# A change to a kernel

A Trainium2 kernel in raw Bass. Each change is traced through the code before it is run; then its result is given, and at the end why.

## The inputs

From the reference program:

~~~python
D_MODEL = 1024
BATCH = 1
SEQ = 128
DEPTH = 1
DEC_BATCH = 1
DEC_SEQ = 1024
PAST_LEN = 128
GRID_W = 64
NH = 4
DK = 128
DV = 256
D_A = NH * DV
CHUNK = 64
POOL_WINDOWS = (2, 4, 8, 16)
POOL_GROUP = 128
D_POOL = POOL_GROUP * len(POOL_WINDOWS)
D_FF = 2816
CONV_W = 3
EPS = 1e-6
IN_SIZES = (NH * DK, NH * DK, D_A, D_A, 2 * NH, 2 * NH, D_POOL, D_MODEL, D_MODEL)
IN_COLS = int(sum(IN_SIZES))
IN_SPLIT_POINTS = [int(s) for s in np.cumsum(IN_SIZES)[:-1]]
kernel_name = 'bidir_mlstm_pool_hybrid_diffusion_step'
_drawn_inputs = setup_inputs
def setup_inputs(seed: int = 0) -> dict:
    key = jax.random.key(seed)
    ks = jax.random.split(key, 32)
    nrm = lambda kk, shape, s: jax.random.normal(kk, shape, jnp.float32) * s
    gain = lambda kk, shape: 1.0 + 0.05 * jax.random.normal(kk, shape, jnp.float32)
    b_i = -1.0 + 0.1 * jax.random.normal(ks[10], (DEPTH, 2 * NH), jnp.float32)
    b_f = jnp.linspace(3.0, 6.0, 2 * NH, dtype=jnp.float32)[None, :] + 0.1 * jax.random.normal(ks[11], (DEPTH, 2 * NH), jnp.float32)
    return {
        'x_prompt': nrm(ks[0], (BATCH, SEQ, D_MODEL), 1.0),
        'x_sample': nrm(ks[1], (DEC_BATCH, DEC_SEQ, D_MODEL), 1.0),
        'state_C': nrm(ks[2], (DEC_BATCH, DEPTH, 2, NH, DK, DV), DK ** -0.5),
        'state_n': nrm(ks[3], (DEC_BATCH, DEPTH, 2, NH, DK), DK ** -0.5),
        'state_m': nrm(ks[4], (DEC_BATCH, DEPTH, 2, NH), 0.5),
        'c': nrm(ks[5], (DEC_BATCH, D_MODEL), 1.0),
        'c_ctx': nrm(ks[6], (D_MODEL,), 1.0),
        'w_ada': nrm(ks[7], (DEPTH, D_MODEL, 6 * D_MODEL), 0.5 * D_MODEL ** -0.5),
        'b_ada': nrm(ks[8], (DEPTH, 6 * D_MODEL), 0.02),
        'g_pre_mix': gain(ks[9], (DEPTH, D_MODEL)),
        'g_post_mix': gain(ks[12], (DEPTH, D_MODEL)),
        'g_pre_ffn': gain(ks[13], (DEPTH, D_MODEL)),
        'g_post_ffn': gain(ks[14], (DEPTH, D_MODEL)),
        'w_in': nrm(ks[15], (DEPTH, D_MODEL, IN_COLS), D_MODEL ** -0.5),
        'b_gates': jnp.concatenate([b_i, b_f], axis=-1),
        'g_head': gain(ks[16], (DEPTH, NH, DV)),
        'w_pool': nrm(ks[17], (DEPTH, len(POOL_WINDOWS), POOL_GROUP, POOL_GROUP), POOL_GROUP ** -0.5),
        'pool_scale': 1.0 + 0.1 * jax.random.normal(ks[18], (DEPTH, D_POOL), jnp.float32),
        'w_br_a': nrm(ks[19], (DEPTH, D_A, D_MODEL), D_A ** -0.5),
        'w_br_b': nrm(ks[20], (DEPTH, D_POOL, D_MODEL), D_POOL ** -0.5),
        'w_out': nrm(ks[21], (DEPTH, D_MODEL, D_MODEL), D_MODEL ** -0.5),
        'w_up': nrm(ks[22], (DEPTH, D_MODEL, 2 * D_FF), D_MODEL ** -0.5),
        'conv_w': nrm(ks[23], (DEPTH, CONV_W, 2 * D_FF), CONV_W ** -0.5),
        'conv_b': nrm(ks[24], (DEPTH, 2 * D_FF), 0.02),
        'w_down': nrm(ks[25], (DEPTH, D_FF, D_MODEL), D_FF ** -0.5),
    }
def setup_inputs(seed=0):
    import zlib
    import numpy as np
    out = dict(_drawn_inputs(seed))
    spreads = {}
    factors = {'state_C': 8.0,
     'state_n': 8.0,
     'state_m': 8.0,
     'g_post_mix': 3.6,
     'g_pre_ffn': 2.813,
     'g_post_ffn': 3.944,
     'g_head': 6.949,
     'conv_b': 7.567,
     'pool_scale': 2.842}
    for name, (base, spread) in spreads.items():
        noise = np.random.default_rng([zlib.crc32(name.encode()), seed]).standard_normal(out[name].shape)
        drawn = base * np.exp(spread * noise) if base else spread * noise
        out[name] = __import__('jax').numpy.asarray(drawn.astype(out[name].dtype))
    for name, factor in factors.items():
        out[name] = (out[name] * factor).astype(out[name].dtype)
    return out
~~~

## The kernel

This version passes the check below. Parts that the changes do not touch are left out, as marked.

~~~python
import numpy as np
import concourse.bass as bass
from concourse import mybir
F32 = mybir.dt.float32
F32R = mybir.dt.float32r
BF16 = mybir.dt.bfloat16
ALU = mybir.AluOpType
ACT = mybir.ActivationFunctionType
P = 128
DM = 1024
KD = DM // P
CTX = 128
LAT = 1024
T = CTX + LAT
NT = T // P
# ... lines 16 to 18 left out
NH = 4
# ... lines 20 to 51 left out
    out[:, H_MASK + P:H_MASK + 2 * P] = np.where(s >= t, 0.0, NEG)
    for g, win in enumerate(WINDOWS):
        at = H_POOL + g * (ROW + CTX)
        for cols in (ROW, CTX):
            for c in range(cols):
                lo, hi = max(c - win // 2, 0), min(c + win // 2, cols)
                out[:, at + c] = np.float32(1.0) / np.float32(hi - lo)
            at += cols
    return out
def plan():
    rest = [("o", j) for j in range(8)] + [("ga", j) for j in range(8)] + [("gb", j) for j in range(8)]
    mains = [("gates", 0), ("q", 0), ("v", 0), ("v", 1)] + [("u", g) for g in range(4)]
    mains += [("k", 0)]
    seg_start = len(mains)
# ... lines 66 to 72 stand in the diff
        mains += seg
    return mains, seg_start
def build(nc, x_prompt, x_sample, state_C, state_n, state_m, c, c_ctx, w_ada, b_ada, g_pre_mix, g_post_mix,
          g_pre_ffn, g_post_ffn, w_in, b_gates, g_head, w_pool, pool_scale, w_br_a, w_br_b, w_out, w_up,
# ... lines 77 to 83 stand in the diff
    LS = 5
    GSLOTS = 3
    SEEN = (NT - 1) // 2
    HALF = SEEN + 1
    KV_BANK = (7, 4)
    ADA0 = 16
    AG = ADA0 * P // 512
    DVE_GROUP, PE_CELLS = 2, 2
    DVE_CELLS = KD - PE_CELLS
    ADA_PARTS = (1, 2, 2, 4)
    RU = 4
    RQ = 1 + TB
    S_BR = NM
    S_YA = S_BR + 8
# ... lines 98 to 100 left out
    for s in range(RU, NM):
        if (s == RU or s >= SEG) and s - 2 not in NORM_AT and ADA0 + len(ADA_AT) < 48:
# ... lines 103 to 107 left out
    for s in range(1, NM):
# ... lines 109 to 117 left out
    def pool_steps(m):
        groups = [mains[m - 2][1]] if m >= 2 and mains[m - 2][0] == "u" and m < SEG else []
        return groups + [mains[m - 1][1]] if m == SEG - 1 else groups
    VALUE_TILES = (((0,), (1, 2), (3, 4)), ((5,), (6, 7), (8,)))
    TURN_AT = {SEG + NT * (h + 1) + (5 if h < NH - 2 else 3) + j: (h, j) for h in range(NH - 1) for j in range(2)}
    HG = 2 * (NH - 1)
# ... lines 124 to 132 left out
    for m, (kind, idx) in enumerate(mains):
# ... lines 134 to 145 left out
    for j in range(2):
        use_of[("hm", 2 * (NH - 1) + j)] = len(uses)
# ... lines 148 to 156 left out
    def unit_done_q(s):
        return main_q(s, NB - 1) + 1
    def values_q(h):
        return unit_done_q(mains.index(("v", 2 * h + 1)))
    base = [(nc.sbuf_base + 63) // 64 * 64]
    def place(name, shape, dt=F32, at=None):
        size = int(np.prod(shape[1:])) * (2 if dt == BF16 else 4)
        off = base[0] if at is None else at
        if at is None:
            base[0] += (size + 31) // 32 * 32
        return nc.alloc_sbuf_tensor_at(name, shape, dt, offset=off)
# ... lines 168 to 170 left out
    condT = place("condT", [P, 2, KD])
    coefA1 = place("coefA1", [P, KD, 2])
    coefA2 = place("coefA2", [P, KD, 2])
    coefG = place("coefG", [P, 2, 2, KD])
    stat = place("stat", [P, 4, NT])
    hstat = place("hstat", [P, 2, NT])
    den_rec = place("den_rec", [P, 8])
    HH0 = base[0]
    H_hi = place("H_hi", [P, KD, T], F32R)
    H_lo = place("H_lo", [P, KD, T], F32R)
    ring_hi = place("ring_hi", [P, RS, 1024], F32R)
    ring_lo = place("ring_lo", [P, RS, 1024], F32R)
    raw = place("raw", [P, RS, 1024])
    R = base[0]
# ... lines 185 to 191 stand in the diff
            kT[i] = kT[0]
            VT0 = base[0]
            base[0] += 4 * T
        vaug[i] = place(f"vaug{i}", [P, NT, VW])
        if i == 0:
            SC0 = base[0]
            work = [place(f"work{j}", [P, T]) for j in range(2)]
        HM1 = base[0]
        hm[i] = place(f"hm{i}", [P, NT, DV])
    stage = [place(f"stage{i}", [P, T]) for i in range(2)]
    base_of_gates = base[0]
    kw_lo = place("kw_lo", [P, 2, P], F32R)
    GE = place("GE", [P, GSLOTS, 2, 2, P])
    Pt_hi = place("Pt_hi", [P, 2, P], F32R)
    v_hi = place("v_hi", [P, 2, VP], F32R, at=VT0)
    v_lo = place("v_lo", [P, 2, DV], F32R, at=VT0 + (8 * VP + 31) // 32 * 32)
    a_tok = place("a_tok", [P, NT, 2, NH])
    en_tok = place("en_tok", [P, NT, 2, NH])
    ST0 = base[0]
    Cst = place("Cst", [P, 2, VW])
    Cctx = place("Cctx", [P, 2, VW])
    AT0 = base[0]
# ... lines 214 to 218 left out
    part_hi = place("part_hi", [P, 2, P], F32R, at=base[0] - 2048 * SEEN + 1024)
    mod_row = place("mod_row", [1, 2 * P], at=base[0] - 2048 * SEEN + 1024)
    ada_part = place("ada_part", [P, 2, P])
    part_lo = place("part_lo", [P, 2, P], F32R, at=base[0] - 1024)
    mod_rows = place("mod_rows", [2 * ROWS, P], at=base[0] - 512)
    coef_rows = place("coef_rows", [32, P], at=base[0] - 1024)
# ... lines 225 to 227 left out
    assert base[0] <= nc.sbuf_usable_end, (base[0], nc.sbuf_usable_end)
# ... lines 229 to 253 left out
    pT_hi = place("pT_hi", [P, 4, T], F32R, at=R)
    pF = place("pF", [P, 4, T], at=SC0)
    pT_lo = place("pT_lo", [P, 4, T], F32R, at=SC0)
# ... lines 257 to 330 left out
    z_gates = nc.dram_tensor("z_gates", (2, NH, NT, 2, P), F32, kind="Internal").ap()
# ... lines 332 to 337 left out
    S = nc.alloc_semaphore
# ... lines 339 to 346 left out
    done0, evac0 = S("done0"), S("evac0")
# ... lines 348 to 357 left out
    att_scores, att_cached, att_exps, att_weights = S("att_scores"), S("att_cached"), S("att_exps"), S("att_weights")
# ... lines 359 to 362 left out
    pooled_in, pooled_hi_done, pooled_lo_done = S("pooled_in"), S("pooled_hi_done"), S("pooled_lo_done")
# ... lines 364 to 395 left out
    def unit_source(s):
        if s < NM:
            kind, idx = mains[s]
# ... lines 399 to 411 left out
    def stage_order():
        out = []
        for m, (kind, idx) in enumerate(mains):
# ... lines 415 to 420 left out
        return out + [("hm", 2 * NH - 2), ("hm", 2 * NH - 1)]
# ... lines 422 to 503 left out
    for n, (what, t) in enumerate([("half", t) for t in (1, 2, 3, 4, 0, 5, 6, 7, 8)] + [("rest", t) for t in (5, 6, 7, 8)]
                                  + [("root", t) for t in (5, 6, 7, 8)]
                                  + [(what, t) for t in LAST_TILES + (0,) for what in ("rest", "root")]):
        (root_of if what == "root" else stat_of)[what, t] = n + 1
    for n, (what, t) in enumerate([("half", t) for t in (1, 2, 3, 4, 0, 5, 6, 7, 8)] + [("rest", t) for t in (5, 6, 7, 8)]
                                  + [("rest", t) for t in LAST_TILES + (0,)]):
# ... lines 510 to 526 left out
    def gate_row_tiles(r, d):
        return Gt[r][32 * d:32 * d + NH, :].rearrange("p (t s) -> p t s", s=P)
    def evac_main(act, q0, dst, scale, after_first, last=0):
        for b in range(NB):
            act.wait_ge(done0, q0 + b + 1)
            act.activation(dst[:, b * BW:(b + 1) * BW], ps[:, b, 0:BW], ACT.Copy, scale=scale).then_inc(evac0, 1)
            if b == last:
                after_first()
    def free_slot(eng, s):
        if s < RS or s in (RU + 1, RU + 2):
            return
        if s - RS < S_BR:
            eng.wait_ge(done0, unit_done_q(s - RS + (s - RS < NM and mains[s - RS][0] == "v" and mains[s - RS][1] % 2 == 0)))
# ... lines 540 to 549 left out
    def quarter_tiles(eng, done, k, before, lo=0, hi=8):
# ... lines 551 to 563 left out
    with nc.Block() as block:
        @block.sync
        def _(sp):
# ... lines 567 to 603 left out
            for n, it in enumerate(raw_items):
# ... lines 605 to 620 left out
                if it[0] == "unit" and 0 <= it[1] - SEG < NT * NH:
                    gates_load(it[1] - SEG)
# ... lines 623 to 764 left out
            sp.wait_ge(new_state_stored, 16 * 4 * NH)
            sp.wait_ge(new_m_stored, 32)
        @block.gpsimd
        def _(pool):
# ... lines 769 to 790 left out
            for h in range(NH):
# ... lines 792 to 800 left out
                if h:
                    pool.wait_ge(evac0, values_q(min(h + 1, NH - 1)))
# ... lines 803 to 811 left out
                if h == NH - 1:
                    pool.wait_ge(evac0, 3 * use_of[("hm", 2 * (NH - 2) + 1)] + 3)
                    for g in range(4):
                        pool.wait_ge(*store_of[("pool", g)])
                        pool.dma_start(pF[:, g, :], Z["pool"][g]).then_inc(pooled_in, 16)
            for w, (what, d) in enumerate(loads):
                if w == 0:
                    pool.wait_ge(att_state, 2 * (NT * NH - 1))
                if w == 1:
                    pool.wait_ge(mod_rows_stored, 16 * ROWS)
                    pool.dma_start(mod_rows[:, :], z_mod.rearrange("a (c p) -> (a c) p", p=P)).then_inc(mod_rows_in, 16)
                    pool.wait_ge(att_outputs, 2 * NT * NH)
                    pool.wait_ge(att_state, 2 * NT * NH)
                    pool.wait_ge(new_state_stored, 16 * 4 * NH)
                pool.wait_ge(*store_of[(what, d)])
                if w >= LS:
                    last, e = loads[w - LS]
                    if last == "gb":
                        pool.wait_ge(evac1, NB * (e + 1))
                    elif last in ("o", "hm"):
                        pool.wait_ge(tile_used, HEAD_ORDER.index(e) + 1)
# ... lines 833 to 897 left out
        def _(pe):
            def take0(q):
                if q >= 3:
                    pe.wait_ge(evac0, q - 2)
            def mm3(out, whi, wlo, xhi, xlo, first, last):
                pe.matmul(out, whi, xhi, start=first, stop=False)
                pe.matmul(out, whi, xlo, start=False, stop=False)
                return pe.matmul(out, wlo, xhi, start=False, stop=last)
# ... lines 906 to 936 left out
            def ada_rows(g, k0=0, k1=KD, last=KD):
                if g == 3 and k0 == 0:
                    pe.wait_ge(row_read, 2)
                for k in range(k0, k1):
                    if k % (KD // ADA_PARTS[g]) == 0:
                        pe.wait_ge(ada_part_in(g, k), 16)
                    mm = pe.matmul(ps[0:2, ROW_BANK[g], :], condT[:, :, k], adaw[:, g, k, :], start=(k == 0), stop=(k == last - 1))
                if k1 == last:
# ... lines 945 to 1004 left out
                        if b or j:
                            mm = pe.matmul(out, H_hi[:, k, tok], vg0_lo[:, k, :], start=False, stop=(k == KD - 1))
                    if b == 0 and j == 0:
                        pe.wait_ge(lo_ready, 4)
                        for k in range(KD):
                            mm = pe.matmul(out, H_hi[:, k, tok], vg0_lo[:, k, :], start=False, stop=(k == KD - 1))
                    mm.then_inc(done0, 1)
            for b in range(NB):
                q = 3 * use_of["gates"] + b
                take0(q)
                pe.wait_ge(evac0, RQ * (b + 1))
                for j in range(TB):
                    mm = pe.transpose(ps[:, b, j * P:(j + 1) * P], gate_tok[:, b * TB + j, :], ident[:, :])
                mm.then_inc(done0, 1)
# ... lines 1019 to 1026 stand in the diff
                        pe.wait_ge(att_weights, NT * (h - 1) + HALF)
                        pe.wait_ge(att_cached, SEEN * h)
                if i >= 1:
                    pe.wait_ge(att_weights, NT * h + i)
                if i >= 2:
                    pe.wait_ge(att_cached, SEEN * h + i - 1)
                for d, cx in enumerate(step_tiles(i)):
                    if i or d == 0:
                        tok = slice(cx * P, (cx + 1) * P)
                        pe.matmul(ps[:, bank, d * P:(d + 1) * P], kT[v][:, tok], qT[v][:, tok], start=True, stop=True)
                        mm = pe.transpose(ps[:, bank, (2 + d) * P:(3 + d) * P], kT[v][:, tok], ident[:, :])
                mm.then_inc(att_scores, 1)
            def attention_values(h, i, d):
                e = h * 9 + i
                cx = 0 if i == 0 else (i, NT - i)[d]
                v = h % 2
                pe.wait_ge(att_weights, e + 1)
                if i == 0 and d == 0:
                    pe.wait_ge(evac0, values_q(h))
# ... lines 1046 to 1073 left out
            def turn(one, q0):
                for b in range(NB):
                    take0(q0 + b)
                    for j in range(TB):
                        mm = one(ps[:, b, j * P:(j + 1) * P], b * TB + j)
                    mm.then_inc(done0, 1)
            def hm_turn(h, j):
                pe.wait_ge(hscaled, h + 1)
                turn(lambda o, t: pe.transpose(o, hm[h % 2][:, t, j * P:(j + 1) * P], ident[:, :]),
                     3 * use_of[("hm", 2 * h + j)])
            for m, (kind, idx) in enumerate(mains):
                seg = m - SEG
                if m in TURN_AT:
                    hm_turn(*TURN_AT[m])
# ... lines 1088 to 1094 stand in the diff
                    ada_sum(ADA0)
                pe.wait_ge(lo_ready, m + 2 if kind == "v" and idx % 2 == 0 else m + 1)
                for b in range(NB):
                    take0(q0 + b)
                    if b == 2 and m > RU and m in ADA_AT:
                        pe.wait_ge(evac0, q0 + 1)
                    if kind == "v":
                        value_product(m, idx % 2, b).then_inc(done0, 1)
                    else:
                        block_product(ps[:, b, 0:BW], m, b, KD, H_hi, H_lo).then_inc(done0, 1)
# ... lines 1105 to 1110 stand in the diff
                    if m < NM - 1:
                        attention_values(seg // NT, seg % NT, 0)
                    attention_values(seg // NT, seg % NT, 1)
                for group in pool_steps(m):
                    if group == 0:
                        pe.wait_ge(small_in, 16 * 9)
                    pe.wait_ge(group_pooled, group + 2)
                    q1 = 3 * use_of[("pool", group)]
                    for b in range(NB):
                        take0(q1 + b)
                        pe.matmul(ps[:, b, 0:BW], wpool[:, group, :], mixed[group % 2][:, b * BW:(b + 1) * BW],
                                  start=True, stop=True).then_inc(done0, 1)
                if m == SEG - 3:
                    pe.wait_ge(gate_rows_ready, 1)
# ... lines 1125 to 1129 left out
            for d in range(KD):
                s = S_BR + d
                if d == 0:
                    pe.wait_ge(pooled_lo_done, 4)
                    pe.wait_ge(att_weights, NT * NH)
                pe.wait_ge(lo_ready, s + 1)
                for b in range(NB):
                    if b == NB - 1 and d == 0:
                        pe.wait_ge(att_outputs, 2 * NT * NH)
                    if d:
                        pe.wait_ge(evac1, 3 * (d - 1) + b + 1)
                    block_product(ps[:, 3 + b, 0:BW], s, b, 4, pT_hi, pT_lo).then_inc(done1, 1)
                if d in (1, 2):
                    hm_turn(NH - 1, d - 1)
# ... lines 1144 to 1163 left out
            def out_product(t):
# ... lines 1165 to 1173 left out
                for n, k in enumerate(order):
# ... lines 1175 to 1177 left out
                    for x, w, first, last in ((H_hi, whi, True, False), (H_hi, wlo, False, False), (H_lo, whi, False, True)):
                        for hb in range(2):
                            mm = pe.matmul(ps[:, bank + hb, :], x[:, k, tok], w[:, hb * 512:(hb + 1) * 512],
                                           start=(n == 0 and first), stop=(n == KD - 1 and last))
                    if t == NT - 1 and k == KD - 1:
                        mm.then_inc(ring_read, 1)
                    if t - 2 in NORM_AFTER:
                        second_norm(NORM_AFTER.index(t - 2), n)
# ... lines 1186 to 1240 left out
            def down_mm(bank, xhi, xlo, whi, wlo, first, last):
# ... lines 1242 to 1244 left out
                return pe.matmul(out, xlo, whi, start=False, stop=last)
            def down_tile(n, t):
                p, j = down_cell(n)
                d = n % DR
                if j == 0:
# ... lines 1250 to 1255 left out
                    elif p == 2:
                        pe.wait_ge(first_copied, TILE_ORDER.index(t) + 1)
# ... lines 1258 to 1301 left out
            def first_up(half, b):
                bank, done = ((0, done0), (3, done1))[half]
                r = (S_FF + half) % RS
                if b == 0:
                    pe.wait_ge(lo_ready, S_FF + half + 1)
                    pe.wait_ge(evac2, NT) if half else pe.wait_ge(evac0, Q_FF)
# ... lines 1308 to 1330 left out
        def _(act):
# ... lines 1332 to 1336 left out
            def hi_split(s):
# ... lines 1338 to 1343 left out
                act.activation(split_of(s)[0][:, 0:w], raw[:, n % RS, 0:w], ACT.Copy).then_inc(hi_ready, 1)
            def ff_hi(j):
# ... lines 1346 to 1354 left out
                act.activation(ring_hi[:, r, :], raw[:, n0 % RS, :], ACT.Copy).then_inc(hi_ready, 1)
# ... lines 1356 to 1369 left out
            def row_copy(n):
                act.wait_ge(row_done, n + 1)
                act.activation(ada_row[:, n, :], ps[0:2, ROW_BANK[n], :], ACT.Copy).then_inc(row_read, 1)
# ... lines 1373 to 1376 left out
            act.activation(vT[:, :], ps[:, 7, 0:NV], ACT.Copy).then_inc(vec_done, 1)
# ... lines 1378 to 1396 left out
            def query_evac(b):
                act.wait_ge(done0, RQ * b + 1)
                act.activation(qT[0][:, b * BW:(b + 1) * BW], ps[:, RQ * b % 3, 0:BW], ACT.Copy, scale=QSCALE).then_inc(evac0, 1)
            def value_evac(t):
# ... lines 1401 to 1404 left out
                act.activation(vaug[0][:, t, 0:DV], ps[:, q % 3, 0:DV], ACT.Copy)
                act.activation(gate_tok[:, t, :].rearrange("p (g c) -> p g c", c=32)[:, :, 0:4],
                               ps[:, q % 3, DV:DV + 16].rearrange("p (g c) -> p g c", c=4), ACT.Copy).then_inc(evac0, 1)
            def gate_evac(b):
# ... lines 1409 to 1413 left out
                act.activation(Gt[1][0:GR, tok], ps[64:64 + GR, b, 0:BW], ACT.Identity, bias=gbias[0:GR, 1:2]).then_inc(evac0, 1)
            def value_hi(j):
                n = raw_n(2 + j)
                act.wait_ge(landed[n % RS], 16 * (n // RS + 1))
                act.activation(value_part(j, "hi"), value_part(j, "raw"), ACT.Copy).then_inc(hi_ready, 1)
# ... lines 1419 to 1446 left out
            act.wait_ge(evac0, 3 * use_of["gates"] + NB)
# ... lines 1448 to 1455 left out
            def put(item, q_end):
                w = stage_no[item]
                act.wait_ge(evac0, q_end)
                act.dma_start(Z[item[0]][item[1]], stage[w % 2][:, :]).then_inc(stored[w % 2], 16)
            def evac_copy(q0, dst, scale=None, func=ACT.Copy):
                for b in range(NB):
# ... lines 1462 to 1467 left out
                    act.activation(out, src, func, **kw_).then_inc(evac0, 1)
# ... lines 1469 to 1474 left out
                w = load_of[(what, d)]
                act.wait_ge(tile_in[w % LS], 16 * (w // LS + 1))
                act.activation(tiles[:, w % LS, :], tiles[:, w % LS, :], ACT.Sigmoid).then_inc(sigmoids_done, 1)
            def value_rounding(h, i):
                v = h % 2
                if h == 0 and i == 0:
                    act.wait_ge(g_rows_stored, 32)
                    act.activation(v_hi[:, :, DV:VP], vaug[0][:, 0:2, DV:VW].to_broadcast([P, 2, VP - DV]), ACT.Copy)
                else:
                    act.wait_ge(att_values, 2 * (h * NT + i))
                if i == 0:
                    act.wait_ge(evac0, values_q(h))
                    act.activation(v_hi[:, 0, 0:DV], vaug[v][:, 0, 0:DV], ACT.Copy).then_inc(v_rounded, 1)
                else:
# ... lines 1489 to 1494 stand in the diff
                    if t:
                        act.wait_ge(head_squares, NT * h + t)
                    out = ps[:, 7, 0:DV] if h == NH - 1 else SC[:, SEEN - 1, 0:2, :].rearrange("p a b -> p (a b)")
                    act.activation(out, hm[h % 2][:, t, :], ACT.Square,
                                   accum_out=hstat[:, 0, t:t + 1]).then_inc(head_squares, 1)
            def hm_roots(h):
                act.wait_ge(head_roots, 2 * h + 1)
                act.activation(hstat[:, 1, :], hstat[:, 0, :], ACT.Sqrt).then_inc(head_roots, 1)
            for m, (kind, idx) in enumerate(mains):
                seg = m - SEG
                if m < RU:
                    continue
                if m in TURN_AT:
                    h, j = TURN_AT[m]
# ... lines 1509 to 1511 left out
                if seg >= 0:
                    value_rounding(seg // NT, seg % NT)
# ... lines 1514 to 1516 left out
                if m in ADA_AT:
# ... lines 1518 to 1522 left out
                    else:
                        if rows_by(m) > 1:
                            act.wait_ge(mod_rows_stored, 16 * (rows_by(m) - 1))
                        act.activation(mod_row[:, :], ps[0:1, 2, 0:2 * P], ACT.Copy)
                if m == SEG - 2:
                    act.wait_ge(gate_rows_ready, 1)
                    link(act.activation(Gt[7][0:GR, :], Gt[7][0:GR, :], ACT.Exp))
                    for d in range(2):
                        act.dma_start(z_gates[d, :, :, 1, :], gate_row_tiles(7, d)).then_inc(e_rows_stored, 16)
                def exps():
                    e = seg + 1
                    if m > RU and m in ADA_AT:
                        act.wait_ge(evac0, q0 + 1)
                        act.dma_start(z_mod[rows_by(m) - 1:rows_by(m), :], mod_row[:, :]).then_inc(mod_rows_stored, 16)
                    if 0 <= e < NT * NH:
                        act.wait_ge(gate_args, e + 1)
                        w = GE[:, e % GSLOTS, :, 0, :]
# ... lines 1540 to 1546 stand in the diff
                elif kind == "u":
                    act.wait_ge(group_pooled, max(idx, 1))
                    for b in range(NB):
                        act.wait_ge(done0, q0 + b + 1)
                        lo = b * BW
                        if b == 0:
                            act.activation(padded[idx % 2][:, CTX_AT:CTX_AT + CTX], ps[:, b, 0:CTX], ACT.Copy)
                            lo = CTX
                        r0, nr = (lo - CTX) // ROW, ((b + 1) * BW - lo) // ROW
                        act.activation(latent_rows(padded[idx % 2], LAT_AT)[:, r0:r0 + nr, :],
                                       ps[:, b, lo - b * BW:BW].rearrange("p (r c) -> p r c", c=ROW), ACT.Copy).then_inc(evac0, 1)
                elif kind == "v":
                    if idx == 2:
                        act.wait_ge(new_m_stored, 32)
                        act.wait_ge(g_rows_stored, 32)
                        act.wait_ge(e_rows_stored, 32)
                    for b, own in enumerate(VALUE_TILES[idx % 2]):
                        act.wait_ge(done0, q0 + b + 1)
                        act.activation(vaug[idx // 2 % 2][:, own[0]:own[-1] + 1, 0:DV],
                                       ps[:, b, 0:len(own) * DV].rearrange("p (t c) -> p t c", c=DV), ACT.Copy).then_inc(evac0, 1)
# ... lines 1567 to 1574 left out
                if seg >= 0 and 1 <= seg % NT < HALF:
                    act.wait_ge(att_weights, seg + 1)
                    parts = 2 if seg % NT == 1 else 4
                    act.activation(SC[:, seg % NT - 1, 0:parts, :], ps[:, 3, 0:parts * P].rearrange("p (a b) -> p a b", b=P),
                                   ACT.Copy).then_inc(att_cached, 1)
                for group in pool_steps(m):
                    q1 = 3 * use_of[("pool", group)]
                    if group == 0:
                        act.wait_ge(gate_rows_ready, 1)
                    st = stage_slot(("pool", group))
                    evac_copy(q1, lambda b: stage[st][:, b * BW:(b + 1) * BW], scale=vT[:, V_PS + group:V_PS + group + 1],
                              func=ACT.Identity)
                    put(("pool", group), q1 + 3)
                if m == SEG - 1:
                    exps()
                if m == SEG - 3:
                    act.wait_ge(gate_cols_done, 1)
                    for src, dst, f, sc_ in ((3, a_tok, ACT.Copy, 1.0), (4, en_tok, ACT.Exp, -1.0)):
                        for d in range(2):
                            ins = act.activation(dst[:, :, d, :], ps[:, src, 0:NT * GR].rearrange("p (t r) -> p t r", r=GR)
# ... lines 1595 to 1602 stand in the diff
                    hm_norm(NORM_AT[m])
                    if m == NM - 1:
                        hm_roots(NORM_AT[m])
            for d in range(KD):
                if d < KD - 1:
                    hi_split(S_BR + d + 2)
                    sig("gb", d + 1)
                k = HEAD_ORDER[d]
                if k < HG:
                    w = load_of[("hm", k)]
                    act.wait_ge(tile_in[w % LS], 16 * (w // LS + 1))
                else:
                    w = load_of[("o", k)]
                    act.wait_ge(head_gated, k - HG + 1)
                act.activation(H_hi[:, k, :], tiles[:, w % LS, :], ACT.Copy).then_inc(head_hi_done, 1)
                if d + 1 < KD and HEAD_ORDER[d + 1] >= HG:
                    sig("o", HEAD_ORDER[d + 1])
                if d in (1, 2):
                    hm_evac(NH - 1, d - 1)
            hi_split(S_BR + KD + 1)
            act.wait_ge(rows_turned, 3)
            link(act.activation(coef_rows[:, :], ps[0:32, 6, 0:P], ACT.Copy))
# ... lines 1625 to 1629 left out
            for b in range(NB):
# ... lines 1631 to 1634 left out
                for k in range(KD):
                    act.activation(H_hi[:, k, tok], mixF[:, k, tok], ACT.Copy).then_inc(mix_hi_done, 1)
# ... lines 1637 to 1661 left out
            def up_hi_split(s, i):
# ... lines 1663 to 1682 left out
                act.activation(up_hi[i][:, :], src, ACT.Copy).then_inc(up_hi_done, 1)
            def quarter_split(k):
# ... lines 1685 to 1688 left out
                for name in ("T2", "T3", "T1", "T4"):
                    ins = act.activation(T_hi[name][:, k, :], T_full[name][:, k, :], ACT.Copy)
# ... lines 1691 to 1713 left out
            def hold(s):
# ... lines 1715 to 1717 left out
                act.activation(split_half(held["g1"][:, :]), pair_bank(SLOT_BANK[7 * s % 4]), ACT.Copy).then_inc(product_held, 1)
# ... lines 1719 to 1724 left out
            def down_split(n):
# ... lines 1726 to 1735 left out
                act.activation(B_hi[d][:, :], w_raw[d][:, :], ACT.Copy)
# ... lines 1737 to 1741 left out
                ins = act.activation(A_hi[d][:, :], src[:, :], ACT.Copy)
                if p in PLAIN_TOO:
                    if n == 2:
                        act.wait_ge(up_lo_done, 7 * NP)
                    ins = act.activation((fk_hi[j] if p == 0 else fc_hi[d])[:, :], f_raw[d][:, :], ACT.Copy)
                ins.then_inc(down_hi_done, 1)
                if 0 <= n - W12_AT < NC:
                    e = n - W12_AT
                    act.activation(W12_hi[e][:, :], X21[e][:, :], ACT.Copy)
# ... lines 1751 to 1803 left out
            def first_copies():
                for n, t in enumerate(TILE_ORDER):
                    act.wait_ge(done2, done_at[0, t])
                    act.activation(c12[:, t, :], ps[:, SET[0][t], :], ACT.Copy).then_inc(first_copied, 1)
                act.wait_ge(done2, done_at[0, "c"])
                act.activation(c0[0][:, :], ps[:, SET[1][0], :], ACT.Copy).then_inc(first_copied, 1)
# ... lines 1810 to 1817 left out
            def rest_squares(t):
                if t == 0:
                    act.wait_ge(done2, done_at[6, "c"])
                    sum_squares("rest", 0, ps[:, SET[1][0], :], stat)
                else:
                    act.wait_ge(evac2, summed_at[6, t - 1] if t < 5 else summed_at[5, t - 5])
                    sum_squares("rest", t, half_tile(t, 1 if t < 5 else 0), stat)
            def root(t):
                act.wait_ge(final_means, mean_of["rest", t])
# ... lines 1827 to 1852 left out
        def _(dve):
# ... lines 1854 to 1858 left out
            def sub_hi(out, full, hi):
                return dve.tensor_tensor(out, full, hi.bitcast(F32), ALU.subtract)
            def lo_split(s):
# ... lines 1862 to 1868 left out
                sub_hi(lo[:, 0:w], raw[:, n % RS, 0:w], hi[:, 0:w]).then_inc(lo_ready, 1)
            def ff_lo(j):
                n0, r = N_FF + j, (S_FF + j) % RS
                dve.wait_ge(hi_ready, S_FF + j)
                sub_hi(ring_lo[:, r, :], raw[:, n0 % RS, :], ring_hi[:, r, :]).then_inc(lo_ready, 1)
# ... lines 1874 to 1880 left out
            sub_hi(gate_lo, wgate[:, :, :], gate_hi).then_inc(lo_ready, 1)
# ... lines 1882 to 1919 left out
            def norm_split(n0, tile, slots, b, ks=range(KD), direct=True):
                for k in ks:
# ... lines 1922 to 1926 left out
                    sub_hi(H_lo[:, k, tok], tile[:, w % slots, :], H_hi[:, k, tok]).then_inc(h_split_done, 1)
            def value_lo(j):
                dve.wait_ge(hi_ready, 2 + j)
                sub_hi(value_part(j, "lo"), value_part(j, "raw"), value_part(j, "hi")).then_inc(lo_ready, 1)
# ... lines 1931 to 1979 left out
            def attention_weights(h, i):
# ... lines 1981 to 1984 left out
                if i < HALF:
                    dve.wait_ge(att_scores, HALF * h + i + 1)
# ... lines 1987 to 1990 left out
                if 1 <= i < HALF:
# ... lines 1992 to 1995 left out
                if i:
                    for d, cx in enumerate(step_tiles(i)):
                        ins = dve.tensor_tensor(qs[:, d, :], qT[v][:, cx * P:(cx + 1) * P], E[:, d, :], ALU.mult)
                for d in range(2 if i < NT - 1 else 0):
                    last = (1 - d) * (P - 1)
                    n = 2 if i == 0 else 2 + d if i < HALF else 3 - d
                    link(dve.tensor_scalar(kw_hi[:, d, :], part(n), W[:, d, last:last + 1], None, ALU.mult))
                    dve.scalar_tensor_tensor(out=kw_lo[:, d, :], in0=part(n), scalar=W[:, d, last:last + 1],
# ... lines 2004 to 2007 left out
                sub_hi(Pt_lo[:, :, :], Pt[:, :, :], Pt_hi[:, :, :])
                dve.wait_ge(v_rounded, e + 1)
                if i == 0:
                    ins = sub_hi(v_lo[:, 0, :], vaug[v][:, 0, 0:DV], v_hi[:, 0, 0:DV])
                else:
                    for d, cx in enumerate(step_tiles(i)):
                        ins = sub_hi(v_lo[:, d, :], vaug[v][:, cx, 0:DV], v_hi[:, d, 0:DV])
                ins.then_inc(att_weights, 1)
            def attention_outputs(h, i, d):
# ... lines 2017 to 2019 left out
                last = (1 - d) * (P - 1)
# ... lines 2021 to 2025 left out
                elif i < NT - 1:
                    dve.scalar_tensor_tensor(out=Cst[:, d, :], in0=Cst[:, d, :], scalar=GE[:, e % GSLOTS, d, 1, last:last + 1],
# ... lines 2028 to 2043 left out
            def ada_products(a):
# ... lines 2045 to 2047 left out
                for k in range(KD):
                    w = raw[:, n % RS, k * P:(k + 1) * P]
                    for cond in range(2):
                        done = 2 * DVE_CELLS + (2 * KD - 1) * (a - ADA0) + 2 * k + cond
                        part = ada_part[:, cond, :]
                        if k == 0:
                            ins = dve.tensor_scalar(part, w, condT[:, cond, k:k + 1], None, ALU.mult)
                        else:
                            dve.wait_ge(ada_mac, done - 1)
                            ins = dve.scalar_tensor_tensor(out=part, in0=w, scalar=condT[:, cond, k:k + 1], in1=part,
                                                           op0=ALU.mult, op1=ALU.add)
                        if k == KD - 1 and cond:
                            if a == ADA0:
                                ins.then_inc(ada_summed, 1)
                            else:
                                link(ins)
                                if a > ADA0 + 1:
                                    dve.wait_ge(mod_rows_stored, 16 * (a - ADA0 - 1))
                                link(dve.tensor_copy(part_hi[:, :, :], ada_part[:, :, :]))
# ... lines 2067 to 2072 stand in the diff
                dve.wait_ge(o_sigmoid, item[1] + 1)
                dve.wait_ge(evac0, 3 * use_of[item] + 3)
                dve.scalar_tensor_tensor(out=st[:, :], in0=st[:, :], scalar=vT[:, V_GH + item[1]:V_GH + item[1] + 1],
                                         in1=work[j][:, :], op0=ALU.mult, op1=ALU.mult).then_inc(head_staged, 1)
            def gate_branch_b(d):
                if d == 4:
                    dve.wait_ge(evac0, Q_P1)
                wb = load_of[("gb", d)] % LS
                dve.wait_ge(sigmoids_done, sigmoids.index(("gb", d)) + 1)
                for b in range(NB):
                    tok = slice(b * BW, (b + 1) * BW)
                    dve.wait_ge(done1, 3 * d + b + 1)
                    dve.tensor_tensor(mixF[:, d, tok], ps[:, 3 + b, 0:BW], tiles[:, wb, tok], ALU.mult).then_inc(evac1, 1)
            def head_scale(h):
# ... lines 2087 to 2093 left out
            def pool_group(g):
# ... lines 2095 to 2100 left out
                dve.wait_ge(evac0, 3 * use_of[("main", mains.index(("u", g)))] + 3)
# ... lines 2102 to 2115 left out
            for m, (kind, idx) in enumerate(mains):
                seg = m - SEG
                if m < RU:
                    continue
                if mains[m - 1][0] == "u":
                    pool_group(mains[m - 1][1])
                if RU < m < SEG:
                    lo_split(m + 2)
                if m == SEG - 1:
                    dve.wait_ge(gate_cols_ready, 1)
                    dve.wait_ge(new_m_stored, 32)
                    dve.wait_ge(e_rows_stored, 32)
                    dve.memset(vaug[0][:, :, DV:VW], 1.0)
                    dve.memset(vaug[1][:, :, DV:VW], 1.0)
                if seg == -1:
                    gate_arguments(0)
                    ada_products(ADA_AT[SEG])
                if seg >= 0:
                    h, i = seg // NT, seg % NT
                    if seg + 1 < NT * NH:
                        gate_arguments(seg + 1)
                    attention_weights(h, i)
                    if m in TURN_AT:
                        head_turned(*TURN_AT[m])
                    if not (kind == "v" and idx % 2):
# ... lines 2141 to 2146 stand in the diff
                    attention_outputs(h, i, 1)
                if kind == "v" and idx % 2:
# ... lines 2149 to 2156 stand in the diff
            def second_coef():
                dve.wait_ge(rows_turned, 2)
                at = ADA0 + 1
                link(dve.tensor_tensor(modT[:, at:48, :], ps[:, 6, P:P + 2 * ROWS].rearrange("p (a c) -> p a c", c=2),
                                       rows(V_BADA + at, ROWS), ALU.add))
                dve.scalar_tensor_tensor(out=coefA2[:, :, :], in0=modT[:, 32:40, :], scalar=1.0, in1=rows(V_GPF, KD),
                                         op0=ALU.add, op1=ALU.mult)
                for n, (mod, gain) in enumerate(((16, V_GQM), (40, V_GQF))):
                    ins = dve.tensor_tensor(coefG[:, n, :, :].rearrange("p c k -> p k c"), modT[:, mod:mod + KD, :],
                                            rows(gain, KD), ALU.mult)
                ins.then_inc(coef2, 1)
            for d in range(KD):
                if d == 4:
                    second_coef()
                k = HEAD_ORDER[d]
                wh = load_of[("o" if k >= HG else "hm", k)]
                if k >= HG:
                    dve.wait_ge(evac0, 3 * use_of[("hm", k)] + 3)
                    dve.wait_ge(sigmoids_done, sigmoids.index(("o", k)) + 1)
# ... lines 2176 to 2183 left out
                sub_hi(H_lo[:, k, :], tiles[:, wh % LS, :], H_hi[:, k, :]).then_inc(tile_used, 1)
            gate_branch_b(KD - 1)
            lo_split(S_BR + KD + 1)
            for d in range(KD):
# ... lines 2188 to 2190 left out
                dve.wait_ge(sigmoids_done, sigmoids.index(("ga", d)) + 1)
                for b in range(NB):
# ... lines 2193 to 2195 left out
                    dve.tensor_tensor(tiles[:, wa, tok], ps[:, b, 0:BW], tiles[:, wa, tok], ALU.mult).then_inc(evac0, 1)
                    dve.wait_ge(evac0, q)
                    ins = dve.tensor_tensor(mixF[:, d, tok], tiles[:, wa, tok], mixF[:, d, tok], ALU.add)
                    if d == KD - 1:
# ... lines 2200 to 2202 left out
                        for k in range(KD):
                            dve.wait_ge(mix_hi_done, b * KD + k + 1)
                            ins = sub_hi(H_lo[:, k, tok], mixF[:, k, tok], H_hi[:, k, tok])
# ... lines 2206 to 2235 left out
            def quarter_split(k):
                dve.wait_ge(quarter_hi, k + 1)
                for name in quarters:
                    ins = sub_hi(T_lo[name][:, k, :], T_full[name][:, k, :], T_hi[name][:, k, :])
# ... lines 2240 to 2275 left out
            def up_lo_split(s, i):
# ... lines 2277 to 2282 left out
                sub_hi(up_lo[i][:, :], src, up_hi[i][:, :]).then_inc(up_lo_done, 1)
            def output_sum(s, i, n, out, base):
# ... lines 2285 to 2289 left out
                dve.tensor_tensor(split_half(held[out][:, :]), split_half(held[base][:, :]),
# ... lines 2291 to 2308 left out
            def down_split(n):
# ... lines 2310 to 2326 left out
                sub_hi(B_lo[d][:, :], w_raw[d][:, :], B_hi[d][:, :])
                src = (X11[j], S3[n % 6], X12[j], X21[j], X11[j], X22[j], X12[j])[p]
                ins = sub_hi(A_lo[d][:, :], src[:, :], A_hi[d][:, :])
                if p == 0:
                    ins = sub_hi(fk_lo[j][:, :], f_raw[d][:, :], fk_hi[j][:, :])
                elif p in PLAIN_TOO:
                    ins = sub_hi(fc_lo[d][:, :], f_raw[d][:, :], fc_hi[d][:, :])
                ins.then_inc(down_ready, 1)
                if 0 < n - W12_AT <= NC:
                    e = n - W12_AT - 1
                    sub_hi(W12_lo[e][:, :], X21[e][:, :], W12_hi[e][:, :])
# ... lines 2338 to 2398 left out
            def product_sums(p, tiles=TILE_ORDER, part=0):
# ... lines 2400 to 2403 left out
                for t in tiles:
                    dve.wait_ge(done2, done_at[p, t])
                    q = ps[:, SET[p % 2][t], :]
                    if p == 1:
                        dve.wait_ge(first_copied, TILE_ORDER.index(t) + 1)
# ... lines 2409 to 2425 left out
            def mean(t):
                dve.wait_ge(final_roots, stat_of["rest", t])
# ... lines 2428 to 2436 left out
            def finish(t):
                i = X1_ORDER.index(t)
# ... lines 2439 to 2511 left out
~~~

## The check

Each version is built for the chip and then run in the instruction-level simulator with its race detector on. The run must end, and the outputs must be finite and agree with the reference within bounds. A version can fail by a data race, a semaphore race, a deadlock, NaN or inf, wrong values, a read of memory that it has not written, or a refusal by the build. The simulator fills memory that was never written with NaN and refuses most reads of bytes that still belong to an earlier tile. The race detector takes semaphore waits and drains, with what follows from them, as order. Queue order serves between TensorE's matmuls and transposes, except in the row-tile case below; on another engine it does not order a compute instruction's write after an earlier compute instruction's read, whatever the distance. It also counts as data races, when nothing orders them, two engines on one PSUM bank and 32-partition quadrant, reads included; two matmuls from different row tiles of one tiling mode into one bank and quadrant; and two Pool instructions in which different Q7 cores both read or both write the same 16 partitions, the cores being counted from each operand's start partition. A wait on an engine's compute instruction covers its earlier compute instructions. Most reads of SBUF or PSUM bytes last written under another tensor's name are refused, padding included.

## Change 1, to the kernel above

~~~diff
--- before.py
+++ after.py
@@ -66,7 +66,7 @@
     for h in range(NH):
         seg = []
         if h + 1 < NH:
-            seg += [("v", 2 * h + 2), ("v", 2 * h + 3), ("q", h + 1)] + rest[:4] + [("k", h + 1)] + rest[4:5]
+            seg += [("v", 2 * h + 2), ("v", 2 * h + 3)] + rest[:5] + [("k", h + 1), ("q", h + 1)]
             rest = rest[5:]
         else:
             seg += rest
@@ -77,7 +77,7 @@
           conv_w, conv_b, w_down, consts, y_prompt, y_sample, new_C, new_n, new_m):
     mains, SEG = plan()
     NM = len(mains)
-    POOL_SPLIT = {SEG + NT * (NH - 1) + 5 + n: groups for n, groups in enumerate(((0,), (1,), (2, 3)))}
+    POOL_SPLIT = {SEG + NT * (NH - 1) + 5 + n: groups for n, groups in enumerate(((1,), (2,), (3,)))}
     NORM_AT = {SEG + NT * (h + 1) + 1: h for h in range(NH - 1)}
     NORM_AT[NM - 1] = NH - 1
     RS = 3
@@ -185,7 +185,12 @@
     qT, kT, vaug, hm = [None, None], [None, None], [None, None], [None, None]
     for i in range(2):
         base_of_head1 = base[0]
-        qT[i] = place(f"qT{i}", [P, T])
+        if i == 0:
+            qT[i] = place("qT", [P, T])
+        else:
+            qT[i] = qT[0]
+            QT0 = base[0]
+            base[0] += 4 * T
         if i == 0:
             kT[i] = place("kT", [P, T])
         else:
@@ -1019,8 +1024,8 @@
             def attention_scores(h, i):
                 v, bank = h % 2, 3
                 if i == 0:
-                    mk = mains.index(("k", h))
-                    pe.wait_ge(evac0, unit_done_q(mk))
+                    last = max(mains.index(("k", h)), mains.index(("q", h)))
+                    pe.wait_ge(evac0, unit_done_q(last))
                     if h == 0:
                         pe.wait_ge(gate_cols_ready, 1)
                     else:
@@ -1088,7 +1093,7 @@
                 q0 = 3 * use_of[("main", m)]
                 if m < RU:
                     continue
-                if seg >= 0 and seg % NT < HALF:
+                if seg >= 0 and seg % NT < HALF and (seg % NT or seg == 0):
                     attention_scores(seg // NT, seg % NT)
                 take0(q0)
                 if m == RU:
@@ -1105,6 +1110,8 @@
                     if b == 0 and m > RU and m in ADA_AT:
                         take0(q0 + 2)
                         ada_sum(ADA_AT[m])
+                    if seg > 0 and seg % NT == 0 and b == 0:
+                        attention_scores(seg // NT, 0)
                     if m == NM - 1 and b == 1:
                         attention_values(NH - 1, NT - 1, 0)
                 if seg >= 0:
@@ -1489,6 +1496,11 @@
                     for d, cx in enumerate(step_tiles(i)):
                         ins = act.activation(v_hi[:, d, 0:DV], vaug[v][:, cx, 0:DV], ACT.Copy)
                     ins.then_inc(v_rounded, 1)
+            def pooled_hi(g):
+                act.wait_ge(pooled_in, 64)
+                if g == 0:
+                    act.wait_ge(att_weights, NT * NH)
+                act.activation(pT_hi[:, g, :], pF[:, g, :], ACT.Copy).then_inc(pooled_hi_done, 1)
             def hm_norm(h):
                 act.wait_ge(att_outputs, 18 * (h + 1))
                 for t in range(NT):
@@ -1540,7 +1552,11 @@
                         act.activation(w, w, ACT.Exp).then_inc(att_exps, 1)
                     if m - 1 in NORM_AT:
                         hm_roots(NORM_AT[m - 1])
+                    if m == NM - 1:
+                        pooled_hi(0)
                 if kind == "q":
+                    if seg >= 0:
+                        act.wait_ge(att_weights, seg + 1)
                     evac_main(act, q0, qT[idx % 2], QSCALE, exps)
                 elif kind == "k":
                     evac_main(act, q0, kT[idx % 2], 1.0, (lambda: None) if m == SEG - 1 else exps)
@@ -1595,8 +1611,7 @@
                                                  [:, :, 32 * d:32 * d + NH], f, scale=sc_)
                     ins.then_inc(gate_cols_ready, 1)
                 for g in POOL_SPLIT.get(m, ()):
-                    act.wait_ge(pooled_in, 64)
-                    act.activation(pT_hi[:, g, :], pF[:, g, :], ACT.Copy).then_inc(pooled_hi_done, 1)
+                    pooled_hi(g)
                 if m == NM - 1:
                     sig("gb", 0)
                 if m in NORM_AT:
@@ -2067,6 +2082,9 @@
                                 sub_hi(part_lo[:, :, :], ada_part[:, :, :], part_hi[:, :, :]).then_inc(ada_summed, 1)
                         else:
                             ins.then_inc(ada_mac, 1)
+            def pooled_lo(g):
+                dve.wait_ge(pooled_hi_done, g if g else 4)
+                sub_hi(pT_lo[:, g, :], pF[:, g, :], pT_hi[:, g, :]).then_inc(pooled_lo_done, 1)
             def head_turned(h, j):
                 item = ("hm", 2 * h + j)
                 st = stage[stage_no[item] % 2]
@@ -2141,6 +2159,8 @@
                         lo_split(m + 2)
                     if m + 1 in ADA_AT:
                         ada_products(ADA_AT[m + 1])
+                    if m == NM - 1:
+                        pooled_lo(0)
                     if m - 1 in NORM_AT:
                         head_scale(NORM_AT[m - 1])
                     attention_outputs(h, i, 0)
@@ -2149,8 +2169,7 @@
                     lo_split(m + 2)
                 if seg >= 0:
                     for g in POOL_SPLIT.get(m, ()):
-                        dve.wait_ge(pooled_hi_done, g + 1)
-                        sub_hi(pT_lo[:, g, :], pF[:, g, :], pT_hi[:, g, :]).then_inc(pooled_lo_done, 1)
+                        pooled_lo(g)
                     if m == NM - 1:
                         gate_branch_b(0)
                         head_scale(NORM_AT[m])
~~~

### Trace

1. Hunks in the diff's order.
- `plan`: q(h+1) moves from segment index 2 to index 8, after k(h+1); five `rest` items take indices 2..6.
- `POOL_SPLIT`: groups become (1,), (2,), (3,) at steps i=5, 6, 7 of head 3.
- Placement: `qT[1]` aliases `qT[0]`; `base[0] += 4 * T` stays and `QT0` gets a name.
- `attention_scores`: the first wait uses the later of k and q.
- PE loop: `attention_scores(h, 0)` for h≥1 goes after block b=0 of its main (bank 3).
- ACT: new `pooled_hi`, with `att_weights` 36 for g=0; called for g=0 from `exps` at m=NM-1.
- ACT: the q evacuation waits `att_weights` seg+1.
- ACT: the `POOL_SPLIT` body becomes `pooled_hi(g)`.
- DVE: new `pooled_lo`, called at NM-1 for g=0 before the outputs, and in the `POOL_SPLIT` loop otherwise.

2. Plan numbers. The prefix is gates, q0, v0, v1, u0..u3, k0, so SEG=9. Three segments hold 2+5+1+1=9 entries and the last holds 24-15=9, so NM=45 as before. The v pair stays at 0 and 1 and k stays at 7. The turns sit at indices 5, 6 (heads 0, 1) and 3, 4 (head 2), which are `rest` entries in both plans. Stage items before hm0 are now r2, r3, r4 instead of r3, r4, so the item two earlier, holding the same stage buffer, is r3 in both. For hm1 it is hm0 in both. Stage numbers come from a function over `mains`, so they follow the plan.

3. Space: qT1 gave 4·1152=4608 bytes and the alias still advances by 4608. All later offsets are unchanged.

4. Is qT overwritten while still read? Readers of head h are the PE matmuls for i=0..4 and DVE's `qs` product for i=1..8. The writer, q(h+1), runs at seg=9h+8. For h=0: `act.wait_ge(att_weights, seg + 1)` is 9, and that increment ends `attention_weights(0, 8)`, after the last `qT` read. The PE reads precede through `att_scores`, on which `attention_weights(h, i)` waits for i<5. For h=2, seg=26, the wait is 27. The write-after-read closes at that wait.

5. Does that wait deadlock? At seg 8 DVE runs `gate_arguments(9)`, then `attention_weights(0, 8)`. It needs no scores, as 8≥HALF. Its `v_rounded` 9 comes from `value_rounding` at the head of the same ACT iteration, and its exponentials came from `exps` at seg 7 (kind k). PE then reaches `attention_values(0, 8, ·)`, which waits `att_weights` 9 and not the q evacuation. If the main carries an ada sum, block 2 waits `evac0` q0+1, which needs the same `att_weights`; DVE supplies it without PE's block 2. No cycle shows.

6. Is the new q seen by its readers? For h=1, `last` is the q main at seg 8, so PE waits for all three of its evacuations before scores(1, 0). DVE at i=0 waits `att_scores` 6, so its reads at i≥1 follow. For h=0, max(8, 1)=8 is still k0.

7. The moved scores. At seg=9, PE does block 0 of v4, then possibly `take0(q0 + 2)` with the ada sum, then scores(1, 0), then block 1. The scores wait on q's evacuations at seg 8, which ACT finishes before its seg-9 work; `take0(q0 + 2)` already asks for the same count. `att_weights` 5 and `att_cached` 4 date from steps 4 of head 0. Could block 0 itself need something behind these scores? It waits `lo_ready` m+2, given by `lo_split(m+1)` in DVE iteration m-1, before DVE blocks on `att_scores` 6. ACT's blocks 1 and 2 of v4 come after PE's scores, which need nothing later from ACT. Bank 3 is distinct from banks 0..2, and its old readers are covered by those two waits. At seg=27 the main is ga7 and the same order holds.

8. Pool regions. `pT_hi` at R is 4·4608 bytes: g=0 lies on qT, g=1 on kT, g=2 and 3 inside vaug0. Head 3 now keeps qT live to its last step.
- g=1 at i=5: the last kT reads are scores(3, 4). ACT at i=4 waited `att_weights` 32 for its caching, and that step waited `att_scores` 20. Closed, although the write is one step earlier.
- g=2 at i=6, g=3 at i=7: vaug0 last served head 2. ACT has passed `att_weights` 32, above 27. Closed.
- g=0: `act.wait_ge(att_weights, NT * NH)` is 36, after `attention_weights(3, 8)` read qT. Closed.

9. Source of the split: `pF` and `pT_lo` share SC0. All four loads are awaited by `pooled_in` 64 before any `pooled_hi`, and they hang on the hm(5) turn at i=4 as before. Each `pooled_lo(g)` rewrites only its own group in place, after ACT read it.

10. Counts. ACT issues g=1, 2, 3, 0, giving `pooled_hi_done` 1, 2, 3, 4. DVE waits `g if g else 4`: 1, 2, 3, 4. A single engine increments, and the Trainium skill states that ScalarE's queue is strict FIFO. `pooled_lo_done` ends at 4 and PE's branch products wait 4.

11. Deadlock at NM-1? DVE does `attention_weights(3, 8)` (count 36), `lo_split`, then `pooled_lo(0)` blocks on 4. ACT reaches `exps` after at most the evacuations of gb7. PE gives block 0 from `lo_ready` and the previous main's block 0 evacuation, and `attention_values(3, 8, 0)` after block 1 waits `att_weights` 36. Outputs of (3, 7) precede on DVE. ACT's `hm_norm(3)`, needing `att_outputs` 72, comes after `exps`, so DVE is released first. The gb branch that calls `exps` is among the left-out lines. Heads need `exps` in every segment entry of that kind, and its guard `0 <= e < NT * NH` together with a roots test suggests an unguarded call; the printed lines do not prove it for NM-1.

12. The head roots. `hm_roots` for heads 0..2 runs in `exps` at index 2, formerly a q main for heads 0 and 1 and now an o or ga main there. DVE's `head_scale` at that m waits for it after `lo_split`. ACT's path needs, among others, block 0, a stage buffer whose store belongs to an earlier main, and DVE's `gate_args` and first `head_roots` increment, both of which DVE issues before it waits for the roots, so no cycle shows.

13. Operand legality: the new calls reuse the old activation and subtract on the same SBUF tensors, so no new operand form appears. The removed `wait_ge(pooled_in, 64)` lives on in `pooled_hi`.

14. Weighing: no fault was found. The riskiest new access is the q evacuation into the single qT, closed by `act.wait_ge(att_weights, seg + 1)`; next is `pT_hi` g=0 over qT, closed by the wait for 36. The residual doubt is the unseen call of `exps` at NM-1 and other hidden waits. The forecast is a pass.

Verdict before the run: it passes the check (chance of passing: 86 in 100).

### Result

The version passed the check.

## Why change 1 passed

A near version failed with a data race:

~~~text
RaceCondition: Single-core race (core 0)
WRITE(pT_hi_126) without proper synchronization with prior op READ(qT_64) which is DVE instruction #1498, but this WRITE is only synchronized with DVE instructions through #1494.
Prior Instruction I-19174 : DVE TensorTensor out=[dt.float32@qs_86_set+128:[[256, 128], [1, 128]]] in=[dt.float32@qT_64_set+512:[[1152, 128], [1, 128]], dt.float32@GE_75_set+1408:[[1536, 128], [1, 128]]] op=AluOpType.mult 
Current Instruction I-14584 : ACT Activation wait:S[pooled_in]>=64 out=[dt.float32r@pT_hi_126_set:[[4608, 128], [1, 1152]]] in=[dt.float32@pF_127_set:[[4608, 128], [1, 1152]], 0, 1, 0] func=ActivationFunctionType.Copy  update:S[pooled_hi_done]++1
~~~

From that version to this one:

~~~diff
--- before.py
+++ after.py
@@ -78,5 +78,5 @@
     mains, SEG = plan()
     NM = len(mains)
-    POOL_SPLIT = {SEG + NT * (NH - 1) + 5 + n: groups for n, groups in enumerate(((0,), (1,), (2, 3)))}
+    POOL_SPLIT = {SEG + NT * (NH - 1) + 5 + n: groups for n, groups in enumerate(((1,), (2,), (3,)))}
     NORM_AT = {SEG + NT * (h + 1) + 1: h for h in range(NH - 1)}
     NORM_AT[NM - 1] = NH - 1
@@ -1497,4 +1497,9 @@
                         ins = act.activation(v_hi[:, d, 0:DV], vaug[v][:, cx, 0:DV], ACT.Copy)
                     ins.then_inc(v_rounded, 1)
+            def pooled_hi(g):
+                act.wait_ge(pooled_in, 64)
+                if g == 0:
+                    act.wait_ge(att_weights, NT * NH)
+                act.activation(pT_hi[:, g, :], pF[:, g, :], ACT.Copy).then_inc(pooled_hi_done, 1)
             def hm_norm(h):
                 act.wait_ge(att_outputs, 18 * (h + 1))
@@ -1548,4 +1553,6 @@
                     if m - 1 in NORM_AT:
                         hm_roots(NORM_AT[m - 1])
+                    if m == NM - 1:
+                        pooled_hi(0)
                 if kind == "q":
                     if seg >= 0:
@@ -1605,6 +1612,5 @@
                     ins.then_inc(gate_cols_ready, 1)
                 for g in POOL_SPLIT.get(m, ()):
-                    act.wait_ge(pooled_in, 64)
-                    act.activation(pT_hi[:, g, :], pF[:, g, :], ACT.Copy).then_inc(pooled_hi_done, 1)
+                    pooled_hi(g)
                 if m == NM - 1:
                     sig("gb", 0)
@@ -2077,4 +2083,7 @@
                         else:
                             ins.then_inc(ada_mac, 1)
+            def pooled_lo(g):
+                dve.wait_ge(pooled_hi_done, g if g else 4)
+                sub_hi(pT_lo[:, g, :], pF[:, g, :], pT_hi[:, g, :]).then_inc(pooled_lo_done, 1)
             def head_turned(h, j):
                 item = ("hm", 2 * h + j)
@@ -2151,4 +2160,6 @@
                     if m + 1 in ADA_AT:
                         ada_products(ADA_AT[m + 1])
+                    if m == NM - 1:
+                        pooled_lo(0)
                     if m - 1 in NORM_AT:
                         head_scale(NORM_AT[m - 1])
@@ -2159,6 +2170,5 @@
                 if seg >= 0:
                     for g in POOL_SPLIT.get(m, ()):
-                        dve.wait_ge(pooled_hi_done, g + 1)
-                        sub_hi(pT_lo[:, g, :], pF[:, g, :], pT_hi[:, g, :]).then_inc(pooled_lo_done, 1)
+                        pooled_lo(g)
                     if m == NM - 1:
                         gate_branch_b(0)
~~~

The single qT is now read until the last step of head 3, while `pT_hi` group 0 lies over it at R. That is where the change could most easily have broken.

In the near version `POOL_SPLIT` still put group 0 at head 3's step 5, and ACT waited only for `pooled_in` 64. The message names the pair. The write of `pT_hi` starts at its first byte. The earlier read is a DVE multiply from `qT` at element 512, column tile 4, with output in the second half of `qs`. `attention_weights` reads tile 4 as d=1 at i=5, where `(i, NT - i)[d]` gives 4. The write was ordered only through DVE #1494, and the read is #1498.

In the passing version group 0 is split in `pooled_hi(0)` at m == NM - 1, behind `act.wait_ge(att_weights, NT * NH)`, that is 36. That count comes from the last instruction of `attention_weights(3, 8)`, after every `qT` read. By the check's stated rule, a wait on an engine's compute instruction covers its earlier compute instructions. Groups 1, 2 and 3 take steps 5 to 7, and `pooled_lo(0)` waits for count 4.

The passing kernel before the change kept q of head 3 in a separate `qT1`, so group 0 met no live reader.

On a chip. No chip run of this version is shown, and a pass in the simulator leaves that open.

The trace in hindsight. The forecast was right. Step 8 decided it: it put group 0 on qT and closed the write with the wait for 36; step 4 closed the q evacuation.

Step 8's "the write is one step earlier" holds: group 1 moved from step 6 to step 5, and scores for kT end at step 4.

Step 11 left open whether `exps` runs at NM-1; the `pooled_lo_done` wait for 4 in the printed PE code needs group 0 split, so the pass settles that it does. Step 8's vaug0 placement, step 2's stage numbers and step 12's stage-buffer claim rested partly on left-out lines. Step 7's and step 11's absence of a cycle is borne out in the simulator.

To carry over. When two alternating buffers become one, recheck every tensor laid over the surviving buffer: its first later write to those bytes must wait for the last reader of the longer-lived data, here DVE's final `qT` read.
